# Re-ordering of start-up transposes, modulation units 14–15 and the pooling-stage scratch rows in the two-layer backbone

A Trainium2 kernel in raw Bass, reviewed for correctness before it was run.

## The reference

~~~python
import math
import jax, jax.numpy as jnp
from jax import lax
import numpy as np
D_MODEL = 1024
BATCH = 1
SEQ = 256
DEPTH = 2
GRID_W = 64
CTX_LEN = 256
N_MIXERS = 4
N_MOD = 9
D_FF = 2816
NORM_EPS = 1e-6
POOL_WINDOWS = (2, 4, 8, 16)
POOL_GROUP = D_MODEL // len(POOL_WINDOWS)
CONV_WIDTH = 31
SHORT_CONV_WIDTH = 3
RET_HEADS = 8
RET_DK_HEAD = D_MODEL // RET_HEADS
RET_DV_HEAD = 2 * RET_DK_HEAD
RET_DK = RET_HEADS * RET_DK_HEAD
RET_DV = RET_HEADS * RET_DV_HEAD
RET_CHUNK = 128
ROPE_BASE = 10000.0
ROPE_SEQ_PAIRS = RET_DK_HEAD // 8
ROPE_GRID_PAIRS = (RET_DK_HEAD // 2 - ROPE_SEQ_PAIRS) // 2
LN2 = math.log(2.0)
N_POOL_LAYERS = (DEPTH + N_MIXERS - 1) // N_MIXERS
N_CONV_LAYERS = (DEPTH + N_MIXERS - 2) // N_MIXERS
N_RET_LAYERS = (DEPTH + N_MIXERS - 3) // N_MIXERS
N_SC_LAYERS = DEPTH // N_MIXERS
CTX_LAST_LAYER = DEPTH - 1 - (DEPTH - 3) % N_MIXERS
kernel_name = 'hybrid_interleaved_diffusion_backbone'
def _rmsnorm(x, g):
    xf = x.astype(jnp.float32)
    y = xf * lax.rsqrt(jnp.mean(xf * xf, axis=-1, keepdims=True) + NORM_EPS) * g.astype(jnp.float32)
    return y.astype(x.dtype)
def _adaln_params(cvec, w, b):
    return (jax.nn.silu(cvec) @ w + b).reshape(cvec.shape[0], N_MOD, D_MODEL)
def _modulated_norm(s, g, m, k):
    return _rmsnorm(s, g) * (1.0 + m[:, 3 * k + 1, None]) + m[:, 3 * k, None]
def _gate(m, k):
    return m[:, 3 * k + 2, None]
def _swiglu(h, wg, wu, wd):
    return (jax.nn.silu(h @ wg) * (h @ wu)) @ wd
def _half_ffn(s, g, m, k, wg, wu, wd):
    h = _modulated_norm(s, g, m, k)
    return s + 0.5 * _gate(m, k) * _swiglu(h, wg, wu, wd)
def _depthwise_conv(u, w):
    pad = (w.shape[0] - 1) // 2
    return lax.conv_general_dilated(u, w[:, None, :].astype(u.dtype), window_strides=(1,),
                                    padding=[(pad, pad)], dimension_numbers=('NWC', 'WIO', 'NWC'),
                                    feature_group_count=u.shape[-1])
def _pool_mixer(h, w_grp, scale):
    B, L, _ = h.shape
    hf = h.astype(jnp.float32)
    cs = jnp.pad(jnp.cumsum(hf, axis=1), ((0, 0), (1, 0), (0, 0)))
    t = jnp.arange(L)
    groups = []
    for g, w in enumerate(POOL_WINDOWS):
        lo = jnp.clip(t - w // 2, 0, L)
        hi = jnp.clip(t + w // 2, 0, L)
        sl = slice(g * POOL_GROUP, (g + 1) * POOL_GROUP)
        csg = cs[..., sl]
        mean = (csg[:, hi] - csg[:, lo]) / (hi - lo).astype(jnp.float32)[None, :, None]
        groups.append(mean - hf[..., sl])
    p = jnp.stack(groups, axis=2).astype(h.dtype)
    y = jnp.einsum('blgc,gcd->blgd', p, w_grp).reshape(B, L, D_MODEL)
    return y * scale
def _conformer_conv(h, w_in, dw, ln_g, ln_b, w_out):
    a, b = jnp.split(h @ w_in, 2, axis=-1)
    u = _depthwise_conv(a * jax.nn.sigmoid(b), dw)
    uf = u.astype(jnp.float32)
    mu = jnp.mean(uf, axis=-1, keepdims=True)
    var = jnp.mean(jnp.square(uf - mu), axis=-1, keepdims=True)
    u = ((uf - mu) * lax.rsqrt(var + NORM_EPS) * ln_g.astype(jnp.float32) + ln_b.astype(jnp.float32)).astype(h.dtype)
    return jax.nn.silu(u) @ w_out
def _short_conv(h, w_in, conv_w, w_out):
    b, cg, u = jnp.split(h @ w_in, 3, axis=-1)
    return (b * _depthwise_conv(cg * u, conv_w)) @ w_out
def _rope_angles(p_seq, p_row, p_col):
    f_seq = ROPE_BASE ** (-jnp.arange(ROPE_SEQ_PAIRS, dtype=jnp.float32) / ROPE_SEQ_PAIRS)
    f_grid = ROPE_BASE ** (-jnp.arange(ROPE_GRID_PAIRS, dtype=jnp.float32) / ROPE_GRID_PAIRS)
    return jnp.concatenate([p_seq[:, None] * f_seq, p_row[:, None] * f_grid, p_col[:, None] * f_grid], axis=-1)
def _rope(x, ang):
    half = x.shape[-1] // 2
    cos = jnp.cos(ang)[None, :, None, :]
    sin = jnp.sin(ang)[None, :, None, :]
    x1, x2 = x[..., :half], x[..., half:]
    return jnp.concatenate([x1 * cos - x2 * sin, x1 * sin + x2 * cos], axis=-1)
def _heads(a, d):
    return a.reshape(a.shape[0], a.shape[1], RET_HEADS, d).astype(jnp.float32)
def _ret_project(h, w_in, ang, with_query):
    if not with_query:
        kv = h @ w_in[:, RET_DK:2 * RET_DK + RET_DV]
        return _rope(_heads(kv[..., :RET_DK], RET_DK_HEAD), ang), _heads(kv[..., RET_DK:], RET_DV_HEAD)
    proj = h @ w_in
    q = _rope(_heads(proj[..., :RET_DK], RET_DK_HEAD), ang) * (RET_DK_HEAD ** -0.5)
    k = _rope(_heads(proj[..., RET_DK:2 * RET_DK], RET_DK_HEAD), ang)
    v = _heads(proj[..., 2 * RET_DK:2 * RET_DK + RET_DV], RET_DV_HEAD)
    g = proj[..., 2 * RET_DK + RET_DV:]
    return k, v, q, g
def _retention_scan(q, k, v, log_gamma, s0):
    B, L, H, _ = q.shape
    dv = v.shape[-1]
    n = L // RET_CHUNK
    def chunks(a):
        return a.reshape(B, n, RET_CHUNK, H, a.shape[-1]).transpose(1, 0, 3, 2, 4)
    i = jnp.arange(RET_CHUNK, dtype=jnp.float32)
    diff = i[:, None] - i[None, :]
    lower = diff >= 0
    dmat = jnp.where(lower, jnp.exp(jnp.where(lower, diff, 0.0)[None] * log_gamma[:, None, None]), 0.0)
    q_dec = jnp.exp((i + 1.0)[None, :] * log_gamma[:, None])[:, :, None]
    k_dec = jnp.exp((RET_CHUNK - 1.0 - i)[None, :] * log_gamma[:, None])[:, :, None]
    chunk_dec = jnp.exp(RET_CHUNK * log_gamma)[:, None, None]
    def step(s, qkv):
        qc, kc, vc = qkv
        scores = jnp.einsum('bhqd,bhkd->bhqk', qc, kc) * dmat
        y = jnp.einsum('bhqk,bhkv->bhqv', scores, vc) + jnp.einsum('bhqd,bhdv->bhqv', qc * q_dec, s)
        s = s * chunk_dec + jnp.einsum('bhkd,bhkv->bhdv', kc * k_dec, vc)
        return s, y
    _, y = lax.scan(step, s0, (chunks(q), chunks(k), chunks(v)))
    return y.transpose(1, 0, 3, 2, 4).reshape(B, L, H, dv)
def _bidirectional(q, k, v, lg, s_fwd, s_bwd):
    y_f = _retention_scan(q, k, v, lg[0], s_fwd)
    y_b = _retention_scan(q[:, ::-1], k[:, ::-1], v[:, ::-1], lg[1], s_bwd)[:, ::-1]
    return y_f + y_b
def _ret_output(y, g, gn_g, w_out):
    B, L = y.shape[:2]
    mu = jnp.mean(y, axis=-1, keepdims=True)
    var = jnp.mean(jnp.square(y - mu), axis=-1, keepdims=True)
    yn = ((y - mu) * lax.rsqrt(var + NORM_EPS)).reshape(B, L, RET_DV) * gn_g.astype(jnp.float32)
    return (jax.nn.silu(g) * yn.astype(g.dtype)) @ w_out
def _retention_mixer(hx, hc, w_in, log_eps, gn_g, w_out, with_ctx_out):
    lg = jnp.log1p(-jnp.exp(log_eps.astype(jnp.float32)))
    Lx, Lc = hx.shape[1], hc.shape[1]
    rows = Lx // GRID_W
    ang_x = _rope_angles(jnp.full((Lx,), float(CTX_LEN), jnp.float32),
                         jnp.repeat(jnp.arange(rows, dtype=jnp.float32), GRID_W),
                         jnp.tile(jnp.arange(GRID_W, dtype=jnp.float32), rows))
    pc = jnp.arange(Lc, dtype=jnp.float32)
    ang_c = _rope_angles(pc, jnp.zeros_like(pc), jnp.zeros_like(pc))
    kx, vx, qx, gx = _ret_project(hx, w_in, ang_x, True)
    if with_ctx_out:
        kc, vc, qc, gc = _ret_project(hc, w_in, ang_c, True)
    else:
        kc, vc = _ret_project(hc, w_in, ang_c, False)
    s_fwd = jnp.einsum('bmhd,hm,bmhv->bhdv', kc, jnp.exp((Lc - 1.0 - pc)[None, :] * lg[0][:, None]), vc)
    s_bwd = jnp.einsum('bmhd,hm,bmhv->bhdv', kc, jnp.exp(pc[None, :] * lg[1][:, None]), vc)
    y_lat = _ret_output(_bidirectional(qx, kx, vx, lg, s_fwd, s_bwd), gx, gn_g, w_out)
    if with_ctx_out:
        zero = jnp.zeros_like(s_fwd)
        y_ctx = _ret_output(_bidirectional(qc, kc, vc, lg, zero, zero), gc, gn_g, w_out)
        return y_lat, y_ctx
    return y_lat, None
def setup_inputs(seed: int = 0) -> dict:
    key = jax.random.key(seed)
    ks = jax.random.split(key, 25)
    D = D_MODEL
    def nrm(k, shape, scale):
        return jax.random.normal(k, shape, jnp.float32) * scale
    base_log_eps = -(5.0 + jnp.arange(RET_HEADS, dtype=jnp.float32)) * LN2
    return {
        'x': nrm(ks[0], (BATCH, SEQ, D), 1.0),
        'c': nrm(ks[1], (BATCH, D), 1.0),
        'ctx': nrm(ks[2], (BATCH, CTX_LEN, D), 1.0),
        'c_ctx': nrm(ks[3], (D,), 1.0),
        'mod_w': nrm(ks[4], (DEPTH, D, N_MOD * D), 0.5 * D ** -0.5),
        'mod_b': nrm(ks[5], (DEPTH, N_MOD * D), 0.02),
        'norm_g': 1.0 + nrm(ks[6], (DEPTH, 3, D), 0.05),
        'final_g': 1.0 + nrm(ks[7], (D,), 0.05),
        'ffn_w_gate': nrm(ks[8], (DEPTH, 2, D, D_FF), D ** -0.5),
        'ffn_w_up': nrm(ks[9], (DEPTH, 2, D, D_FF), D ** -0.5),
        'ffn_w_down': nrm(ks[10], (DEPTH, 2, D_FF, D), D_FF ** -0.5),
        'pool_w': nrm(ks[11], (N_POOL_LAYERS, len(POOL_WINDOWS), POOL_GROUP, POOL_GROUP), POOL_GROUP ** -0.5),
        'pool_scale': 1.0 + nrm(ks[12], (N_POOL_LAYERS, D), 0.1),
        'conv_w_in': nrm(ks[13], (N_CONV_LAYERS, D, 2 * D), D ** -0.5),
        'conv_dw': nrm(ks[14], (N_CONV_LAYERS, CONV_WIDTH, D), CONV_WIDTH ** -0.5),
        'conv_ln_g': 1.0 + nrm(ks[15], (N_CONV_LAYERS, D), 0.05),
        'conv_ln_b': nrm(ks[16], (N_CONV_LAYERS, D), 0.02),
        'conv_w_out': nrm(ks[17], (N_CONV_LAYERS, D, D), D ** -0.5),
        'ret_w_in': nrm(ks[18], (N_RET_LAYERS, D, 2 * RET_DK + 2 * RET_DV), D ** -0.5),
        'ret_log_eps': base_log_eps[None, None, :] + nrm(ks[19], (N_RET_LAYERS, 2, RET_HEADS), 0.1),
        'ret_gn_g': 1.0 + nrm(ks[20], (N_RET_LAYERS, RET_DV), 0.05),
        'ret_w_out': nrm(ks[21], (N_RET_LAYERS, RET_DV, D), RET_DV ** -0.5),
        'sc_w_in': nrm(ks[22], (N_SC_LAYERS, D, 3 * D), D ** -0.5),
        'sc_conv': nrm(ks[23], (N_SC_LAYERS, SHORT_CONV_WIDTH, D), SHORT_CONV_WIDTH ** -0.5),
        'sc_w_out': nrm(ks[24], (N_SC_LAYERS, D, D), D ** -0.5),
    }
def reference(x, c, ctx, c_ctx, mod_w, mod_b, norm_g, final_g, ffn_w_gate, ffn_w_up, ffn_w_down,
              pool_w, pool_scale, conv_w_in, conv_dw, conv_ln_g, conv_ln_b, conv_w_out,
              ret_w_in, ret_log_eps, ret_gn_g, ret_w_out, sc_w_in, sc_conv, sc_w_out):
    for i in range(DEPTH):
        kind, j = i % N_MIXERS, i // N_MIXERS
        ctx_live = i <= CTX_LAST_LAYER
        ctx_full = i < CTX_LAST_LAYER
        m_x = _adaln_params(c, mod_w[i], mod_b[i])
        m_c = _adaln_params(c_ctx[None], mod_w[i], mod_b[i]) if ctx_live else None
        ffn1 = (ffn_w_gate[i, 0], ffn_w_up[i, 0], ffn_w_down[i, 0])
        x = _half_ffn(x, norm_g[i, 0], m_x, 0, *ffn1)
        if ctx_live:
            ctx = _half_ffn(ctx, norm_g[i, 0], m_c, 0, *ffn1)
        hx = _modulated_norm(x, norm_g[i, 1], m_x, 1)
        hc = _modulated_norm(ctx, norm_g[i, 1], m_c, 1) if ctx_live else None
        if kind == 2:
            yx, yc = _retention_mixer(hx, hc, ret_w_in[j], ret_log_eps[j], ret_gn_g[j], ret_w_out[j], ctx_full)
        else:
            if kind == 0:
                mix = lambda h: _pool_mixer(h, pool_w[j], pool_scale[j])
            elif kind == 1:
                mix = lambda h: _conformer_conv(h, conv_w_in[j], conv_dw[j], conv_ln_g[j], conv_ln_b[j], conv_w_out[j])
            else:
                mix = lambda h: _short_conv(h, sc_w_in[j], sc_conv[j], sc_w_out[j])
            yx = mix(hx)
            yc = mix(hc) if ctx_full else None
        x = x + _gate(m_x, 1) * yx
        if ctx_full:
            ctx = ctx + _gate(m_c, 1) * yc
        ffn2 = (ffn_w_gate[i, 1], ffn_w_up[i, 1], ffn_w_down[i, 1])
        x = _half_ffn(x, norm_g[i, 2], m_x, 2, *ffn2)
        if ctx_full:
            ctx = _half_ffn(ctx, norm_g[i, 2], m_c, 2, *ffn2)
    return _rmsnorm(x, final_g)
_drawn_inputs = setup_inputs
def setup_inputs(seed=0):
    import zlib
    import numpy as np
    out = dict(_drawn_inputs(seed))
    spreads = {}
    factors = {'conv_ln_g': 5.436, 'conv_ln_b': 8.0}
    for name, (base, spread) in spreads.items():
        noise = np.random.default_rng([zlib.crc32(name.encode()), seed]).standard_normal(out[name].shape)
        drawn = base * np.exp(spread * noise) if base else spread * noise
        out[name] = __import__('jax').numpy.asarray(drawn.astype(out[name].dtype))
    for name, factor in factors.items():
        out[name] = (out[name] * factor).astype(out[name].dtype)
    return out
~~~

## The kernel before

This version passed the check below.

Parts that the change does not touch are left out, as marked.

~~~python
from contextlib import ExitStack
import concourse.bass as bass
from concourse import mybir
ALU = mybir.AluOpType
AX = mybir.AxisListType
ACT = mybir.ActivationFunctionType
F32 = mybir.dt.float32
F32R = mybir.dt.float32r
P = 128
EPS = 1e-6
POOL_WINDOWS = (2, 4, 8, 16)
PAD = 15
MOD_COLS = 512
BLK = 256
SUB = BLK // P
WARM = 16
DIAG_SLOTS = 8
SQ = 32
CONV_TILES_ON_PE = (5, 6, 7)
def backbone_kernel(nc, x, c, mod_w, mod_b, norm_g, final_g, ffn_w_gate, ffn_w_up, ffn_w_down,
                    pool_w, pool_scale, conv_w_in, conv_dw, conv_ln_g, conv_ln_b, conv_w_out, out):
    _, L, D = x.shape
    DEPTH, _, _, FF = ffn_w_gate.shape
    TAPS = conv_dw.shape[1]
    KT = D // P
    NB = FF // BLK
    NC = D // BLK
    PAIRS = KT // 2
    N_MOD = mod_w.shape[2] // D
    MOD_UNITS = N_MOD * D // MOD_COLS
    MOD_SUB = MOD_COLS // P
    WIDTH = L + 2 * PAD
    REACH = P + max(POOL_WINDOWS) // 2
    LOOPS = (NB - 3) // 2
    assert DEPTH == 2 and L == 256 and KT == 8 and NB == 11 and NC == 4 and TAPS == 2 * PAD + 1
    assert MOD_UNITS == 18
    G0 = [0, NB + 1, 2 * NB + 1, 3 * NB + 1 + NC]
    U0 = [0, NB, 2 * NB, 3 * NB + NC]
    D0 = [0, NB, 2 * NB, 3 * NB + NC]
    GC, UC, DC = 3 * NB + 1, 3 * NB, 3 * NB
    MOD_AT = [4, 16, 26, None]
    MOD_LAST = [NB - 3, NB - 2, NB - 2, -1]
    MOD_MORE = MOD_AT[0] + NB - 2
    MOD_GROUPS = [(0, 4), (4, 15), (15, 16), (16, 26), (26, 36)]
    D_LAST = D0[3] + NB - 2
    NORM_G, FINAL_G = 0, DEPTH * 3 * KT
    POOL_SC, LN_G, LN_B, MOD_B = (FINAL_G + (j + 1) * KT for j in range(4))
    DW = MOD_B + DEPTH * N_MOD * KT
    N_COLS = DW + TAPS * KT
    with ExitStack() as ctx:
        def sb(name, shape, dt=F32):
            return ctx.enter_context(nc.sbuf_tensor(name, shape, dt))
        def psum(name, shape):
            return ctx.enter_context(nc.psum_tensor(name, shape, F32))
        def sem(name):
            return ctx.enter_context(nc.semaphore(name))
# ... lines 57 to 69 left out
        acc = sb("acc", [P, MOD_COLS])
        turned = sb("turned", [P, MOD_COLS])
        part = sb("part", [P, DEPTH * MOD_UNITS, MOD_COLS // SQ])
        csilu = sb("csilu", [P, KT])
        coef = sb("coef", [P, KT])
        gcoef = sb("gcoef", [P, KT])
        edge = sb("edge", [P, len(POOL_WINDOWS), 2, max(POOL_WINDOWS) // 2])
        eps = sb("eps", [P, 1])
        pool_mat = sb("pool_mat", [P, len(POOL_WINDOWS), L // P, REACH])
        mean_w = sb("mean_w", [P, P])
        ident = sb("ident", [P, P])
        x_rows = d_raw[:, 1]
        out_rows = d_raw[:, D_LAST % 2]
        conv = m_raw[:].rearrange("p a k n -> p (a k n)")[:, 0:KT * L].rearrange("p (k t) -> p k t", k=KT)
        vec_rows = scr[:, 0:5 * P].rearrange("p (r n) -> p r n", r=5)
        c_rows = scr[0:KT, 5 * P:6 * P]
        gated = scr[:, 0:512]
        prod = scr[:, 512:1024]
        sq = [scr[:, 512 * j:512 * (j + 1)] for j in range(2)]
        gather = scr[:, 1024:1024 + 2 * P - SQ]
        rstd = scr[:, 1280:1536]
        scaled = [scr[:, 1536 + 256 * j:1792 + 256 * j] for j in range(2)]
        pool_rows = [acc, turned]
        diag = scr[:, 1024:1024 + DIAG_SLOTS * P].rearrange("p (s n) -> p s n", s=DIAG_SLOTS)
        ps_g, ps_u, ps_mod, ps_stat = (psum(n, [P, 512]) for n in ("ps_g", "ps_u", "ps_mod", "ps_stat"))
        ps_d = psum("ps_d", [P, PAIRS, 512])
        CONV_BANK = dict(zip(CONV_TILES_ON_PE, (3, 2, 0)))
        c_in, vec_in, stored = sem("c_in"), sem("vec_in"), sem("stored")
        g_in, u_in = [sem("g_in0"), sem("g_in1")], [sem("u_in0"), sem("u_in1")]
        m_in, d_in = [sem("m_in0"), sem("m_in1")], [sem("d_in0"), sem("d_in1")]
        s_g_hi, s_g_lo, s_u_hi, s_u_lo = sem("g_hi_ready"), sem("g_lo_ready"), sem("u_hi_ready"), sem("u_lo_ready")
        s_d_hi, s_d_lo = sem("d_hi_ready"), sem("d_lo_ready")
        gu_done, d_done = sem("gu_done"), sem("d_done")
        acc_step, turned_ready, part_ready = sem("acc_step"), sem("turned_ready"), sem("part_ready")
        reduced, mcol_ready = sem("reduced"), sem("mcol_ready")
        gated_ready, prod_ready, a_hi_ready, a_lo_ready = (
            sem("gated_ready"), sem("prod_ready"), sem("a_hi_ready"), sem("a_lo_ready"))
        bank_ready, x_ready, sq_ready, stat_step = sem("bank_ready"), sem("x_ready"), sem("sq_ready"), sem("stat_step")
        root_ready, rstd_ready, coef_ready = sem("root_ready"), sem("rstd_ready"), sem("coef_ready")
        scaled_ready, operand_ready, h_hi_ready, h_lo_ready = (
            sem("scaled_ready"), sem("operand_ready"), sem("h_hi_ready"), sem("h_lo_ready"))
        consts_ready, consts_step, c_psum, xt_ready, cols_psum, cols_ready, csilu_ready = (
            sem("consts_ready"), sem("consts_step"), sem("c_psum"), sem("xt_ready"), sem("cols_psum"),
            sem("cols_ready"), sem("csilu_ready"))
        edge_ready, share_ready, rows_psum, rows_ready = (
# ... lines 115 to 129 left out
        NORM_OF_STAGE = [0, 1, 2, 3, 4, 6, 7]
        LN_NORM = 5
        FFN_STAGE = [0, 2, 3, 5]
        FFN_LAYER = [0, 0, 1, 1]
        CONSTS = 4
        POOL_CONSTS = CONSTS + len(POOL_WINDOWS) * (L // P)
# ... lines 136 to 146 left out
        VEC_LOADS = len(vec_loads)
# ... lines 148 to 158 left out
        def _(sp):
# ... lines 160 to 171 left out
            def load_d(n, i, src):
                if n >= 2:
                    sp.wait_ge(s_d_lo, n - 1 + 2 * i)
                elif n == 1:
                    sp.wait_ge(xt_ready, PAIRS)
                sp.dma_start(d_raw[:, n % 2], src).then_inc(d_in[n % 2], 16)
            def load_mod(v, i):
# ... lines 179 to 263 left out
            for n in range(PAIRS):
                sp.wait_ge(out_ready[n % 2], n // 2 + 1)
                cs = slice(n // 2 * (D // 2), (n // 2 + 1) * (D // 2))
                sp.dma_start(out_v[:, n % 2, cs], out_rows[:, n % 2, cs]).then_inc(stored, 16)
            sp.wait_ge(stored, 16 * PAIRS)
        @block.gpsimd
        def _(pool):
            nc.gpsimd.memset(ident[:], 0.0).then_inc(consts_step, 1)
            pool.wait_ge(consts_step, 1)
            nc.gpsimd.affine_select(out=ident[:], in_=ident[:], compare_op=ALU.not_equal, fill=1.0, base=0,
# ... lines 274 to 292 left out
            for g, w in enumerate(POOL_WINDOWS):
# ... lines 294 to 297 left out
                for a, at in enumerate((0, REACH - w // 2)):
                    nc.gpsimd.tensor_copy(mat[:, a, at:at + w // 2], edge[:, g, a, 0:w // 2]).then_inc(consts_step, 1)
                    step += 1
                pool.wait_ge(consts_step, step)
# ... lines 302 to 311 left out
                for a in range(L // P):
                    own = mat[:, a, (P + REACH - L) * a:(P + REACH - L) * a + P]
                    nc.gpsimd.tensor_tensor(own, own, ident[:], ALU.subtract).then_inc(consts_ready, 1)
        @block.scalar
        def _(act):
            def hi_g(n, i=0):
                act.wait_ge(g_in[n % 2], 16 * (n // 2 + 2) + 16 * i)
                if n >= 2:
                    act.wait_ge(gu_done, n - 1 + 2 * i)
                nc.scalar.activation(g_hi[:, n % 2], g_raw[:, n % 2], ACT.Copy).then_inc(s_g_hi, 1)
            def hi_u(n, i=0):
                act.wait_ge(u_in[n % 2], 16 * (n // 2 + 2) + 16 * i)
                if n >= 2:
                    act.wait_ge(gu_done, (n - 1 if n - 2 < NB else n) + 2 * i)
                nc.scalar.activation(u_hi[:, n % 2], u_raw[:, n % 2], ACT.Copy).then_inc(s_u_hi, 1)
            def hi_d(n, i=0):
                act.wait_ge(d_in[n % 2], 16 * (n // 2 + 1 + n % 2) + 16 * i)
                if n >= 2:
                    act.wait_ge(d_done, n - 1 + 2 * i)
                nc.scalar.activation(d_hi[:, n % 2], d_raw[:, n % 2], ACT.Copy).then_inc(s_d_hi, 1)
            def block_gate(f, b, i=0):
                e = NB * f + b
                act.wait_ge(gu_done, G0[f] + b + 1 + 2 * i)
                if e >= 1:
                    act.wait_ge(prod_ready, e + 2 * i)
                nc.scalar.activation(gated, ps_g[:], ACT.Silu).then_inc(gated_ready, 1)
            def block_hi(f, b, i=0):
                act.wait_ge(prod_ready, NB * f + b + 1 + 2 * i)
                if b >= 2:
                    act.wait_ge(d_done, D0[f] + b - 1 + 2 * i)
                nc.scalar.activation(a_hi[:, b % 2].rearrange("p j t -> p (j t)"), prod, ACT.Copy).then_inc(a_hi_ready, 1)
            def steady(f, b, i=0):
# ... lines 344 to 356 left out
            def norm_root(r, source, source_ready):
                nc.scalar.preload_act_table(ACT.Sqrt)
                for q in range(PAIRS):
                    act.wait_ge(*source_ready(q))
                    if q >= 2:
                        act.wait_ge(stat_step, PAIRS * r + q - 1)
                    nc.scalar.activation(sq[q % 2], source[:, 2 * q:2 * q + 2].rearrange("p k t -> p (k t)"),
                                         ACT.Square).then_inc(sq_ready, 1)
                act.wait_ge(stat_step, PAIRS * (r + 1))
                nc.scalar.activation(rstd, ps_stat[:, 0:L], ACT.Sqrt, bias=eps[:]).then_inc(root_ready, 1)
                nc.scalar.preload_act_table(ACT.Silu)
            def norm_tiles(r, shift):
                for k in range(KT):
                    act.wait_ge(scaled_ready, KT * r + k + 1)
                    nc.scalar.activation(wide[:, k, PAD:PAD + L], scaled[k % 2], ACT.Identity,
                                         scale=coef[:, k:k + 1], bias=shift[:, k:k + 1]).then_inc(operand_ready, 1)
                    nc.scalar.activation(h_hi[:, k], scaled[k % 2], ACT.Identity,
                                         scale=coef[:, k:k + 1], bias=shift[:, k:k + 1]).then_inc(h_hi_ready, 1)
            def stage(s, layer, k):
                r = NORM_OF_STAGE[s]
                norm_root(r, xs, lambda q: (x_ready, PAIRS * s + q + 1))
                m = mod_at(layer, 3 * k)
                norm_tiles(r, mcol[:, m:m + KT])
            for dst, src in vec_loads:
                act.dma_start(dst, src).then_inc(vec_in, 16)
            nc.scalar.preload_act_table(ACT.Silu)
            act.wait_ge(c_psum, 1)
            nc.scalar.activation(csilu[:], ps_mod[:, 0:KT], ACT.Silu).then_inc(csilu_ready, 1)
            for q in range(PAIRS):
                act.wait_ge(xt_ready, q + 1)
                nc.scalar.activation(xs[:, 2 * q:2 * q + 2].rearrange("p k t -> p (k t)"), ps_d[:, q], ACT.Copy).then_inc(x_ready, 1)
            act.wait_ge(consts_ready, CONSTS)
            norm_root(0, xs, lambda q: (x_ready, q + 1))
            hi_g(0)
            hi_u(0)
            norm_tiles(0, mcol[:, 0:KT])
            hi_g(1)
            hi_u(1)
            hi_d(0)
            middle(0)
            steady(0, NB - 2)
            block_gate(0, NB - 1)
            block_hi(0, NB - 1)
            hi_g(NB + 1)
            stage(1, 0, 1)
            hi_u(NB + 1)
            hi_d(NB)
            norm_root(2, xs, lambda q: (x_ready, PAIRS * 2 + q + 1))
            hi_g(NB + 2)
            norm_tiles(2, mcol[:, mod_at(0, 6):mod_at(0, 6) + KT])
            middle(1)
            for b in (NB - 2, NB - 1):
                steady(1, b)
            stage(3, 1, 0)
            middle(2)
            for b in (NB - 2, NB - 1):
                steady(2, b)
            stage(4, 1, 1)
            nc.scalar.preload_act_table(ACT.Sigmoid)
            act.wait_ge(h_lo_ready, KT * 5)
            n = [0]
            def diag_tap(upto):
                while n[0] < upto:
                    if n[0] >= DIAG_SLOTS:
                        act.wait_ge(diag_used, n[0] - DIAG_SLOTS + 1)
                    col = DW + n[0] % TAPS * KT + CONV_TILES_ON_PE[n[0] // TAPS]
                    nc.scalar.activation(diag[:, n[0] % DIAG_SLOTS], ident[:], ACT.Copy,
                                         scale=cols[:, col:col + 1]).then_inc(diag_ready, 1)
                    n[0] += 1
            for b in range(NC):
                act.wait_ge(gu_done, GC + b + 1)
                if b >= 1:
                    act.wait_ge(glu_ready, 2 * b)
                src = ps_u[:] if b % 2 == 0 else ps_d[:, 1]
                nc.scalar.activation(gated, src, ACT.Sigmoid).then_inc(glu_gate_ready, 1)
# ... lines 432 to 438 left out
            for j, t in enumerate(CONV_TILES_ON_PE):
                diag_tap(min(TAPS * (j + 1) + DIAG_SLOTS, TAPS * len(CONV_TILES_ON_PE)))
                act.wait_ge(diag_used, TAPS * (j + 1))
                nc.scalar.activation(conv[:, t], ps_d[:, CONV_BANK[t], 0:L], ACT.Copy).then_inc(conv_ready, 1)
            hi_g(G0[3])
            hi_u(U0[3])
            norm_root(LN_NORM, conv, lambda q: (centred, q + 1))
            for k in range(KT):
                act.wait_ge(scaled_ready, KT * LN_NORM + k + 1)
                nc.scalar.activation(wide[:, k, PAD:PAD + L], scaled[k % 2], ACT.Silu, scale=cols[:, LN_G + k:LN_G + k + 1],
                                     bias=cols[:, LN_B + k:LN_B + k + 1]).then_inc(operand_ready, 1)
                act.wait_ge(operand_ready, KT * LN_NORM + k + 1)
                nc.scalar.activation(h_hi[:, k], wide[:, k, PAD:PAD + L], ACT.Copy).then_inc(h_hi_ready, 1)
            hi_d(DC + 2)
# ... lines 453 to 465 left out
            for k in range(KT):
                act.wait_ge(scaled_ready, KT * r + k + 1)
                nc.scalar.activation(wide[:, k, PAD:PAD + L], scaled[k % 2], ACT.Copy,
                                     scale=cols[:, FINAL_G + k:FINAL_G + k + 1]).then_inc(operand_ready, 1)
            for n in (1, 3):
                act.wait_ge(out_psum, n + 1)
                nc.scalar.activation(out_rows[:, n % 2, n // 2 * 512:n // 2 * 512 + 512], ps_d[:, n], ACT.Copy).then_inc(out_ready[1], 1)
        @block.vector
        def _(dve):
            def lo_g(n, i=0):
                dve.wait_ge(s_g_hi, n + 1 + 2 * i)
                dve.tensor_tensor(g_lo[:, n % 2], g_raw[:, n % 2], f32(g_hi[:, n % 2]), ALU.subtract).then_inc(s_g_lo, 1)
            def lo_u(n, i=0):
                dve.wait_ge(s_u_hi, n + 1 + 2 * i)
                dve.tensor_tensor(u_lo[:, n % 2], u_raw[:, n % 2], f32(u_hi[:, n % 2]), ALU.subtract).then_inc(s_u_lo, 1)
            def lo_d(n, i=0):
                dve.wait_ge(s_d_hi, n + 1 + 2 * i)
                dve.tensor_tensor(d_lo[:, n % 2], d_raw[:, n % 2], f32(d_hi[:, n % 2]), ALU.subtract).then_inc(s_d_lo, 1)
            def mod_step(v, k, i=0):
                raw = {1: g_raw, 2: u_raw}.get(v, m_raw)
                arrived = {1: g_in, 2: u_in}.get(v, m_in)
                h = k // 4
                if k % 4 == 0:
                    dve.wait_ge(arrived[h], (16 * (v - 1) if v >= 3 else 16) + 32 * i)
                wk = raw[:, h].rearrange("p k n -> p (k n)")[:, (k % 4) * MOD_COLS:(k % 4 + 1) * MOD_COLS]
                if k == 0:
                    if v >= 1:
                        dve.wait_ge(turned_ready, v + 2 * i)
                    dve.tensor_scalar(acc[:], wk, csilu[:, 0:1], None, ALU.mult).then_inc(acc_step, 1)
                else:
                    dve.wait_ge(acc_step, 8 * v + k + 16 * i)
                    dve.scalar_tensor_tensor(out=acc[:], in0=wk, scalar=csilu[:, k:k + 1], in1=acc[:],
                                             op0=ALU.mult, op1=ALU.add).then_inc(acc_step, 1)
            def mod_turn(v, i=0):
                dve.wait_ge(acc_step, 8 * v + 8 + 16 * i)
                if v >= 1:
                    dve.wait_ge(part_ready, v + 2 * i)
                dve.transpose(turned[:], acc[:]).then_inc(turned_ready, 1)
            def mod_sum(v, i=0):
                dve.wait_ge(turned_ready, v + 1 + 2 * i)
                dve.tensor_reduce(part[:, bass.ds(unit_at(v) + 2 * i, 1)], turned[:].rearrange("p (m q) -> p m q", q=SQ),
                                  AX.X, ALU.add).then_inc(part_ready, 1)
            def mod_unit(v):
                for k in range(KT):
                    mod_step(v, k)
                mod_turn(v)
                mod_sum(v)
            def mod_out(group):
                first, end = MOD_GROUPS[group]
                dve.wait_ge(reduced, group + 1)
                dve.tensor_tensor(mcol[:, first * MOD_SUB:end * MOD_SUB], ps_mod[:, 0:(end - first) * MOD_SUB],
                                  cols[:, MOD_B + first * MOD_SUB:MOD_B + end * MOD_SUB], ALU.add).then_inc(mcol_ready, 1)
            def block_out(f, b, i=0):
                e = NB * f + b
                dve.wait_ge(gated_ready, e + 1 + 2 * i)
                if e >= 1:
                    dve.wait_ge(a_lo_ready, e + 2 * i)
                dve.tensor_tensor(prod, gated, ps_u[:], ALU.mult).then_inc(prod_ready, 1)
                dve.wait_ge(a_hi_ready, e + 1 + 2 * i)
                dve.tensor_tensor(a_lo[:, b % 2].rearrange("p j t -> p (j t)"), prod,
                                  f32(a_hi[:, b % 2].rearrange("p j t -> p (j t)")), ALU.subtract).then_inc(a_lo_ready, 1)
            def steady(f, b, i=0):
                block_out(f, b, i)
                last = MOD_AT[f] + b - 1 if MOD_AT[f] and 1 <= b <= MOD_LAST[f] + 1 else None
                this = MOD_AT[f] + b if b <= MOD_LAST[f] else None
                if last is not None:
                    mod_turn(last, i)
                lo_g(G0[f] + b + 2, i)
                if last is not None:
                    mod_sum(last, i)
                if this is not None:
                    mod_step(this, 0, i)
                lo_u(U0[f] + b + 2, i)
                if this is not None:
                    mod_step(this, 1, i)
                lo_d(D0[f] + b + 1, i)
                if this is not None:
                    for k in range(2, KT):
                        mod_step(this, k, i)
                if (f, b) == (0, NB - 2):
                    mod_unit(MOD_MORE)
                    mod_unit(MOD_MORE + 1)
            def middle(f):
                steady(f, 0)
                with dve.Fori(0, LOOPS) as i:
                    steady(f, 1, i)
                    steady(f, 2, i)
            def norm_coef(s, layer, k):
                g = NORM_G + (layer * 3 + k) * KT
                m = mod_at(layer, 3 * k + 1)
                dve.scalar_tensor_tensor(out=coef[:], in0=mcol[:, m:m + KT], scalar=1.0, in1=cols[:, g:g + KT],
                                         op0=ALU.add, op1=ALU.mult).then_inc(coef_ready, 1)
            def residual(s, wait, gate):
                for q in range(PAIRS):
                    dve.wait_ge(*wait(q))
                    for k in (2 * q, 2 * q + 1):
# ... lines 562 to 565 left out
                dve.wait_ge(root_ready, r + 1)
                dve.reciprocal(rstd, rstd).then_inc(rstd_ready, 1)
                dve.wait_ge(rstd_ready, r + 1)
            def scale_tile(r, k, source):
                if k >= 2:
                    if r in (NORM_OF_STAGE[6], LN_NORM):
                        dve.wait_ge(operand_ready, KT * r + k - 1)
                    else:
                        dve.wait_ge(h_hi_ready, KT * r + k - 1)
                dve.tensor_tensor(scaled[k % 2], source[:, k], rstd, ALU.mult).then_inc(scaled_ready, 1)
            def pool_copy(g):
                dve.wait_ge(rows_psum, g + 1)
                if g == 0:
                    dve.wait_ge(turned_ready, MOD_GROUPS[2][1])
                elif g == 1:
                    dve.wait_ge(part_ready, MOD_GROUPS[2][1])
                else:
                    dve.wait_ge(bank_ready, 3 + g - 1)
                dve.tensor_copy(pool_rows[g % 2][:], (ps_g, ps_u)[g % 2][:]).then_inc(rows_ready, 1)
            def norm_tiles(r):
                for k in range(KT):
                    scale_tile(r, k, xs)
                    if k >= 1:
                        norm_lo(r, k - 1)
                    if r == 1 and k in (4, 6):
                        pool_copy(k // 2 - 2)
                norm_lo(r, KT - 1)
            def norm_lo(r, k):
                dve.wait_ge(h_hi_ready, KT * r + k + 1)
                dve.tensor_tensor(h_lo[:, k], wide[:, k, PAD:PAD + L], f32(h_hi[:, k]), ALU.subtract).then_inc(h_lo_ready, 1)
            def stage_norm(s):
                norm_rstd(NORM_OF_STAGE[s])
                norm_tiles(NORM_OF_STAGE[s])
            def half_gate(layer, k):
                m = mod_at(layer, 3 * k + 2)
                dve.tensor_scalar(gcoef[:], mcol[:, m:m + KT], 0.5, None, ALU.mult).then_inc(coef_ready, 1)
            def ffn_bank(f):
                k = [0, 2, 3, 5][f]
                return lambda q: (bank_ready, 3 * k + q + 1) if q < PAIRS - 1 else (d_done, D0[f] + NB)
            dve.wait_ge(edge_ready, 2 * len(POOL_WINDOWS))
            dve.reciprocal(edge[:], edge[:]).then_inc(share_ready, 1)
            dve.wait_ge(csilu_ready, 1)
            mod_unit(0)
            mod_unit(1)
            dve.wait_ge(cols_psum, 1)
            dve.tensor_copy(cols[:], ps_u[:, 0:N_COLS]).then_inc(cols_ready, 1)
            mod_unit(2)
            norm_rstd(0)
            mod_unit(3)
            lo_g(0)
            mod_out(0)
            dve.wait_ge(mcol_ready, 1)
            dve.wait_ge(cols_ready, 1)
            norm_coef(0, 0, 0)
            dve.wait_ge(coef_ready, 1)
            norm_tiles(0)
            lo_u(0)
            lo_g(1)
            lo_u(1)
            lo_d(0)
            middle(0)
            steady(0, NB - 2)
            block_out(0, NB - 1)
            mod_unit(MOD_MORE + 2)
            mod_out(1)
            dve.wait_ge(mcol_ready, 2)
            norm_coef(1, 0, 1)
            half_gate(0, 0)
            dve.wait_ge(coef_ready, 3)
            residual(1, ffn_bank(0), gcoef)
            stage_norm(1)
            mod_out(2)
            pool_copy(2)
            pool_copy(3)
            m = mod_at(0, 5)
            dve.tensor_tensor(gcoef[:], mcol[:, m:m + KT], cols[:, POOL_SC:POOL_SC + KT], ALU.mult).then_inc(coef_ready, 1)
            dve.wait_ge(mcol_ready, 3)
            norm_coef(2, 0, 2)
            dve.wait_ge(coef_ready, 5)
            residual(2, lambda q: (bank_ready, 3 + q + 1) if q < PAIRS - 1 else (gu_done, NB + 1), gcoef)
            lo_g(NB + 1)
            lo_u(NB + 1)
            stage_norm(2)
            lo_d(NB)
            lo_g(NB + 2)
            middle(1)
            for b in (NB - 2, NB - 1):
                steady(1, b)
            mod_out(3)
            dve.wait_ge(mcol_ready, 4)
            norm_coef(3, 1, 0)
            half_gate(0, 2)
            dve.wait_ge(coef_ready, 7)
            residual(3, ffn_bank(1), gcoef)
            stage_norm(3)
            middle(2)
            for b in (NB - 2, NB - 1):
                steady(2, b)
            mod_out(4)
            dve.wait_ge(mcol_ready, 5)
            norm_coef(4, 1, 1)
            half_gate(1, 0)
            dve.wait_ge(coef_ready, 9)
            residual(4, ffn_bank(2), gcoef)
            stage_norm(4)
# ... lines 671 to 676 left out
            taps_done = [0]
            def taps(tiles, first, end):
                if first == 0:
                    dve.wait_ge(glu_ready, max(tiles) + 1)
# ... lines 681 to 722 left out
            norm_coef(5, 1, 2)
            dve.wait_ge(coef_ready, 10)
            m = mod_at(1, 5)
            residual(5, lambda q: (bank_ready, 3 * 4 + q + 1) if q < PAIRS - 1 else (d_done, DC + NC), mcol[:, m:m + KT])
# ... lines 727 to 733 left out
            half_gate(1, 2)
            dve.wait_ge(coef_ready, 11)
            residual(6, ffn_bank(3), gcoef)
            r = NORM_OF_STAGE[6]
# ... lines 738 to 745 left out
        def _(pe):
# ... lines 747 to 750 left out
            def gate_up(g, u, lo_from, i=0, banks=None):
# ... lines 752 to 759 left out
                for n, (k, todo) in enumerate(order):
# ... lines 761 to 764 left out
                    for dst, hi, lo, slot in todo:
                        for j in range(SUB):
                            mm = mm3(dst[:, j * L:(j + 1) * L], hi[:, slot, k, j * P:(j + 1) * P],
                                     lo[:, slot, k, j * P:(j + 1) * P], h_hi[:, k], h_lo[:, k],
                                     start=(k == 0 and j == 0), stop=(k == KT - 1))
                mm.then_inc(gu_done, 1)
            def ffn_block(f, b, i=0):
                e = NB * f + b
                if e >= 1:
                    pe.wait_ge(prod_ready, e + 2 * i)
                gate_up(G0[f] + b, U0[f] + b, KT * NORM_OF_STAGE[FFN_STAGE[f]] if b == 0 else None, i)
            def mod_reduce(group):
                first, end = MOD_GROUPS[group]
                pe.wait_ge(part_ready, end)
                if group >= 1:
                    pe.wait_ge(mcol_ready, group)
                for m in range(P // SQ):
                    sums = part[:, first:end].rearrange("p v (j m) -> p m (v j)", m=P // SQ)[:, m]
                    mm = pe.matmul(ps_mod[:, 0:(end - first) * MOD_SUB], gather[:, P - SQ - SQ * m:2 * P - SQ - SQ * m],
                                   sums, start=(m == 0), stop=(m == P // SQ - 1), skip_group_check=True)
                mm.then_inc(reduced, 1)
            def down_unit(d, first, m_hi, m_lo, tiles, i=0, stop=False):
                for j in range(SUB):
                    for k in tiles:
# ... lines 789 to 792 left out
            def last_down(d, m_hi, m_lo, group=None):
                for q in range(PAIRS):
                    mm = down_unit(d, False, m_hi, m_lo, (2 * q, 2 * q + 1), stop=True)
                    mm.then_inc(bank_ready if q < PAIRS - 1 else d_done, 1)
                    if q == 0 and group is not None:
                        mod_reduce(group)
# ... lines 799 to 810 left out
            def ffn(f):
# ... lines 812 to 817 left out
                if f == 0:
                    mod_reduce(1)
                ffn_down(f, NB - 1)
            def stat(r):
                for q in range(PAIRS):
                    pe.wait_ge(sq_ready, PAIRS * r + q + 1)
                    for k in (0, 1):
                        mm = pe.matmul(ps_stat[:, 0:L], mean_w[:], sq[q % 2][:, k * L:(k + 1) * L],
                                       start=(q == 0 and k == 0), stop=(q == PAIRS - 1 and k == 1), skip_group_check=True)
                    mm.then_inc(stat_step, 1)
            def keep_clock():
                for n in range(WARM):
                    pe.matmul(ps_g[:, 0:P], mean_w[:], mean_w[:], start=True, stop=True, skip_group_check=True)
            pe.wait_ge(consts_ready, 1)
            pe.wait_ge(c_in, 16)
            pe.transpose(ps_mod[:, 0:KT], c_rows, ident[0:KT, 0:KT]).then_inc(c_psum, 1)
            pe.wait_ge(vec_in, 16 * VEC_LOADS)
            at = 0
            for r, n in enumerate((MOD_B, N_MOD * KT, N_MOD * KT, TAPS * KT // 2, TAPS * KT // 2)):
                mm = pe.transpose(ps_u[:, at:at + n], vec_rows[0:n, r, :], ident[0:n, 0:n])
                at += n
            mm.then_inc(cols_psum, 1)
            pe.wait_ge(d_in[1], 16)
            for q in range(PAIRS):
                for k in (0, 1):
                    for a in range(L // P):
                        mm = pe.transpose(ps_d[:, q, k * L + a * P:k * L + (a + 1) * P],
                                          x_rows[:, a, (2 * q + k) * P:(2 * q + k + 1) * P], ident[:])
                mm.then_inc(xt_ready, 1)
            pe.wait_ge(consts_ready, CONSTS)
            stat(0)
            mod_reduce(0)
            ffn(0)
            stat(1)
            keep_clock()
            mod_reduce(2)
            pe.wait_ge(s_g_lo, NB + 1)
            slot = NB % 2
            pe.wait_ge(prod_ready, NB)
            pe.wait_ge(consts_ready, POOL_CONSTS)
            def pool_product(g):
                pe.wait_ge(h_lo_ready, KT * 1 + 2 * g + 2)
                if g >= 2:
                    pe.wait_ge(rows_ready, g - 1)
                for a in range(L // P):
                    for j in range(SUB):
                        at = slice(P * a, P * (a + 1))
                        mm = mm3((ps_g, ps_u)[g % 2][:, a * BLK:(a + 1) * BLK], h_hi[:, 2 * g + j, at], h_lo[:, 2 * g + j, at],
                                 g_hi[:, slot, 2 * g + j], g_lo[:, slot, 2 * g + j], start=(a == 0 and j == 0), stop=(j == SUB - 1))
                mm.then_inc(rows_psum, 1)
            def pool_tokens(g):
                pe.wait_ge(rows_ready, g + 1)
                for m in range(SUB):
                    for a in range(L // P):
                        reach = slice(m * L + (L - REACH) * a, m * L + (L - REACH) * a + REACH)
                        mm = pe.matmul(ps_d[:, g, reach], pool_rows[g % 2][:, a * BLK + m * P:a * BLK + (m + 1) * P],
                                       pool_mat[:, g, a], start=(m == 0 and a == 0), stop=(a == L // P - 1), skip_group_check=True)
                mm.then_inc(bank_ready if g < PAIRS - 1 else gu_done, 1)
            pool_product(0)
            pool_product(1)
            pool_tokens(0)
            pool_product(2)
            pool_tokens(1)
            pool_product(3)
            pool_tokens(2)
            pool_tokens(3)
            stat(2)
            keep_clock()
            for f in (1, 2):
                ffn(f)
                stat(NORM_OF_STAGE[f + 2])
                keep_clock()
            for b in range(NC):
                if b >= 2:
                    pe.wait_ge(glu_ready, 2 * (b - 1))
                gate_up(GC + b, UC + b, KT * 4 if b == 0 else None, banks=None if b % 2 == 0 else (ps_d[:, 0], ps_d[:, 1]))
            n = 0
            for t in CONV_TILES_ON_PE:
                pe.wait_ge(glu_ready, t + 1)
                for w in range(TAPS):
                    pe.wait_ge(diag_ready, n + 1)
                    mm = pe.matmul(ps_d[:, CONV_BANK[t], 0:L], diag[:, n % DIAG_SLOTS], wide[:, t, w:w + L],
                                   start=(w == 0), stop=(w == TAPS - 1), skip_group_check=True)
                    mm.then_inc(diag_used, 1)
                    n += 1
            for n, k in enumerate((0, 1) + CONV_TILES_ON_PE + (2, 3, 4)):
                if k in CONV_TILES_ON_PE:
                    pe.wait_ge(conv_ready, CONV_TILES_ON_PE.index(k) + 1)
                else:
                    pe.wait_ge(tap_step, TAPS * 2 - 1 + k if k < 2 else TAPS * 5 - 4 + k)
                mm = pe.matmul(ps_mod[:, 0:L], mean_w[:], conv[:, k], start=(n == 0), stop=(n == KT - 1), skip_group_check=True)
            mm.then_inc(mu_ready, 1)
            stat(LN_NORM)
            keep_clock()
# ... lines 912 to 924 left out
            for n in range(PAIRS):
                a, half = n % 2, n // 2
                for k in range(KT // 2):
                    dt = half * (KT // 2) + k
                    pe.wait_ge(operand_ready, KT * r + dt + 1)
                    mm = pe.transpose(ps_d[:, n, k * P:(k + 1) * P], wide[:, dt, PAD + a * P:PAD + (a + 1) * P], ident[:])
                mm.then_inc(out_psum, 1)
_INS = ['x', 'c', 'mod_w', 'mod_b', 'norm_g', 'final_g', 'ffn_w_gate', 'ffn_w_up', 'ffn_w_down', 'pool_w',
        'pool_scale', 'conv_w_in', 'conv_dw', 'conv_ln_g', 'conv_ln_b', 'conv_w_out']
def kernel(**inputs):
# ... lines 935 to 941 left out
    for name in _INS:
        a = _np.ascontiguousarray(inputs[name])
        arrays[f"in_{name}_dram"] = a
        args.append(nc.dram_tensor(f"in_{name}_dram", a.shape, _mybir.dt.from_np(a.dtype), kind="ExternalInput").ap())
    x = inputs['x']
    out = nc.dram_tensor("out_0_dram", x.shape, _mybir.dt.from_np(_np.dtype(x.dtype)), kind="ExternalOutput").ap()
# ... lines 948 to 951 left out
~~~

## The change

The change shortens the start and the first FFN-to-pool hand-over. At start-up the tensor engine transposes x before the small parameter vectors, and the vector engine finishes modulation unit 2 before it copies `cols`. The pooling rows move out of `acc`/`turned` into free scratch, so modulation unit 15 can be split around `stage_norm(1)`. Its reduction and `mod_out(2)` then slide behind `residual(2)`, off the critical path.

~~~diff
--- before.py
+++ after.py
@@ -13,8 +13,9 @@
 MOD_COLS = 512
 BLK = 256
 SUB = BLK // P
 WARM = 16
+PRE_STEPS = 4
 DIAG_SLOTS = 8
 SQ = 32
 CONV_TILES_ON_PE = (5, 6, 7)
 def backbone_kernel(nc, x, c, mod_w, mod_b, norm_g, final_g, ffn_w_gate, ffn_w_up, ffn_w_down,
@@ -40,9 +41,9 @@
     GC, UC, DC = 3 * NB + 1, 3 * NB, 3 * NB
     MOD_AT = [4, 16, 26, None]
     MOD_LAST = [NB - 3, NB - 2, NB - 2, -1]
     MOD_MORE = MOD_AT[0] + NB - 2
-    MOD_GROUPS = [(0, 4), (4, 15), (15, 16), (16, 26), (26, 36)]
+    MOD_GROUPS = [(0, 4), (4, 14), (14, 16), (16, 26), (26, 36)]
     D_LAST = D0[3] + NB - 2
     NORM_G, FINAL_G = 0, DEPTH * 3 * KT
     POOL_SC, LN_G, LN_B, MOD_B = (FINAL_G + (j + 1) * KT for j in range(4))
     DW = MOD_B + DEPTH * N_MOD * KT
@@ -88,9 +89,9 @@
         sq = [scr[:, 512 * j:512 * (j + 1)] for j in range(2)]
         gather = scr[:, 1024:1024 + 2 * P - SQ]
         rstd = scr[:, 1280:1536]
         scaled = [scr[:, 1536 + 256 * j:1792 + 256 * j] for j in range(2)]
-        pool_rows = [acc, turned]
+        pool_rows = [scr[:, 512 * j:512 * (j + 1)] for j in range(2)]
         diag = scr[:, 1024:1024 + DIAG_SLOTS * P].rearrange("p (s n) -> p s n", s=DIAG_SLOTS)
         ps_g, ps_u, ps_mod, ps_stat = (psum(n, [P, 512]) for n in ("ps_g", "ps_u", "ps_mod", "ps_stat"))
         ps_d = psum("ps_d", [P, PAIRS, 512])
         CONV_BANK = dict(zip(CONV_TILES_ON_PE, (3, 2, 0)))
@@ -376,11 +377,11 @@
                 r = NORM_OF_STAGE[s]
                 norm_root(r, xs, lambda q: (x_ready, PAIRS * s + q + 1))
                 m = mod_at(layer, 3 * k)
                 norm_tiles(r, mcol[:, m:m + KT])
+            nc.scalar.preload_act_table(ACT.Silu)
             for dst, src in vec_loads:
                 act.dma_start(dst, src).then_inc(vec_in, 16)
-            nc.scalar.preload_act_table(ACT.Silu)
             act.wait_ge(c_psum, 1)
             nc.scalar.activation(csilu[:], ps_mod[:, 0:KT], ACT.Silu).then_inc(csilu_ready, 1)
             for q in range(PAIRS):
                 act.wait_ge(xt_ready, q + 1)
@@ -400,8 +401,9 @@
             hi_g(NB + 1)
             stage(1, 0, 1)
             hi_u(NB + 1)
             hi_d(NB)
+            act.wait_ge(gu_done, NB + 1)
             norm_root(2, xs, lambda q: (x_ready, PAIRS * 2 + q + 1))
             hi_g(NB + 2)
             norm_tiles(2, mcol[:, mod_at(0, 6):mod_at(0, 6) + KT])
             middle(1)
@@ -504,10 +506,10 @@
             def mod_sum(v, i=0):
                 dve.wait_ge(turned_ready, v + 1 + 2 * i)
                 dve.tensor_reduce(part[:, bass.ds(unit_at(v) + 2 * i, 1)], turned[:].rearrange("p (m q) -> p m q", q=SQ),
                                   AX.X, ALU.add).then_inc(part_ready, 1)
-            def mod_unit(v):
-                for k in range(KT):
+            def mod_unit(v, first=0):
+                for k in range(first, KT):
                     mod_step(v, k)
                 mod_turn(v)
                 mod_sum(v)
             def mod_out(group):
@@ -543,9 +545,8 @@
                     for k in range(2, KT):
                         mod_step(this, k, i)
                 if (f, b) == (0, NB - 2):
                     mod_unit(MOD_MORE)
-                    mod_unit(MOD_MORE + 1)
             def middle(f):
                 steady(f, 0)
                 with dve.Fori(0, LOOPS) as i:
                     steady(f, 1, i)
@@ -574,15 +575,11 @@
                         dve.wait_ge(h_hi_ready, KT * r + k - 1)
                 dve.tensor_tensor(scaled[k % 2], source[:, k], rstd, ALU.mult).then_inc(scaled_ready, 1)
             def pool_copy(g):
                 dve.wait_ge(rows_psum, g + 1)
-                if g == 0:
-                    dve.wait_ge(turned_ready, MOD_GROUPS[2][1])
-                elif g == 1:
-                    dve.wait_ge(part_ready, MOD_GROUPS[2][1])
-                else:
+                if g >= 2:
                     dve.wait_ge(bank_ready, 3 + g - 1)
-                dve.tensor_copy(pool_rows[g % 2][:], (ps_g, ps_u)[g % 2][:]).then_inc(rows_ready, 1)
+                dve.tensor_copy(pool_rows[g % 2], (ps_g, ps_u)[g % 2][:]).then_inc(rows_ready, 1)
             def norm_tiles(r):
                 for k in range(KT):
                     scale_tile(r, k, xs)
                     if k >= 1:
@@ -606,11 +603,11 @@
             dve.reciprocal(edge[:], edge[:]).then_inc(share_ready, 1)
             dve.wait_ge(csilu_ready, 1)
             mod_unit(0)
             mod_unit(1)
+            mod_unit(2)
             dve.wait_ge(cols_psum, 1)
             dve.tensor_copy(cols[:], ps_u[:, 0:N_COLS]).then_inc(cols_ready, 1)
-            mod_unit(2)
             norm_rstd(0)
             mod_unit(3)
             lo_g(0)
             mod_out(0)
@@ -625,27 +622,31 @@
             lo_d(0)
             middle(0)
             steady(0, NB - 2)
             block_out(0, NB - 1)
-            mod_unit(MOD_MORE + 2)
+            mod_unit(MOD_MORE + 1)
             mod_out(1)
             dve.wait_ge(mcol_ready, 2)
             norm_coef(1, 0, 1)
             half_gate(0, 0)
             dve.wait_ge(coef_ready, 3)
             residual(1, ffn_bank(0), gcoef)
+            for k in range(PRE_STEPS):
+                mod_step(MOD_MORE + 2, k)
             stage_norm(1)
-            mod_out(2)
             pool_copy(2)
             pool_copy(3)
+            mod_unit(MOD_MORE + 2, PRE_STEPS)
             m = mod_at(0, 5)
             dve.tensor_tensor(gcoef[:], mcol[:, m:m + KT], cols[:, POOL_SC:POOL_SC + KT], ALU.mult).then_inc(coef_ready, 1)
+            dve.wait_ge(coef_ready, 4)
+            residual(2, lambda q: (bank_ready, 3 + q + 1) if q < PAIRS - 1 else (gu_done, NB + 1), gcoef)
+            lo_g(NB + 1)
+            mod_out(2)
             dve.wait_ge(mcol_ready, 3)
             norm_coef(2, 0, 2)
+            lo_u(NB + 1)
             dve.wait_ge(coef_ready, 5)
-            residual(2, lambda q: (bank_ready, 3 + q + 1) if q < PAIRS - 1 else (gu_done, NB + 1), gcoef)
-            lo_g(NB + 1)
-            lo_u(NB + 1)
             stage_norm(2)
             lo_d(NB)
             lo_g(NB + 2)
             middle(1)
@@ -830,28 +831,27 @@
                     pe.matmul(ps_g[:, 0:P], mean_w[:], mean_w[:], start=True, stop=True, skip_group_check=True)
             pe.wait_ge(consts_ready, 1)
             pe.wait_ge(c_in, 16)
             pe.transpose(ps_mod[:, 0:KT], c_rows, ident[0:KT, 0:KT]).then_inc(c_psum, 1)
-            pe.wait_ge(vec_in, 16 * VEC_LOADS)
-            at = 0
-            for r, n in enumerate((MOD_B, N_MOD * KT, N_MOD * KT, TAPS * KT // 2, TAPS * KT // 2)):
-                mm = pe.transpose(ps_u[:, at:at + n], vec_rows[0:n, r, :], ident[0:n, 0:n])
-                at += n
-            mm.then_inc(cols_psum, 1)
             pe.wait_ge(d_in[1], 16)
             for q in range(PAIRS):
                 for k in (0, 1):
                     for a in range(L // P):
                         mm = pe.transpose(ps_d[:, q, k * L + a * P:k * L + (a + 1) * P],
                                           x_rows[:, a, (2 * q + k) * P:(2 * q + k + 1) * P], ident[:])
                 mm.then_inc(xt_ready, 1)
+            pe.wait_ge(vec_in, 16 * VEC_LOADS)
+            at = 0
+            for r, n in enumerate((MOD_B, N_MOD * KT, N_MOD * KT, TAPS * KT // 2, TAPS * KT // 2)):
+                mm = pe.transpose(ps_u[:, at:at + n], vec_rows[0:n, r, :], ident[0:n, 0:n])
+                at += n
+            mm.then_inc(cols_psum, 1)
             pe.wait_ge(consts_ready, CONSTS)
             stat(0)
             mod_reduce(0)
             ffn(0)
             stat(1)
             keep_clock()
-            mod_reduce(2)
             pe.wait_ge(s_g_lo, NB + 1)
             slot = NB % 2
             pe.wait_ge(prod_ready, NB)
             pe.wait_ge(consts_ready, POOL_CONSTS)
@@ -881,8 +881,9 @@
             pool_product(3)
             pool_tokens(2)
             pool_tokens(3)
             stat(2)
+            mod_reduce(2)
             keep_clock()
             for f in (1, 2):
                 ffn(f)
                 stat(NORM_OF_STAGE[f + 2])
~~~

## The check

The check is the build for the chip, then a run in the instruction-level simulator with its race detector on. The run must end, and the outputs must be finite and agree with the reference within bounds. The ways it can end:

A. it passes
B. a data race: two accesses to the same memory (SBUF, PSUM or DRAM) that nothing orders, a PSUM bank conflict among them
C. a semaphore race: a wait that different increments can meet, or an increment or clear that is not ordered with a wait and can change what the wait sees
D. deadlock or hang: instructions wait on each other for ever, whether the build finds the cycle, the simulator stops, or the run times out
E. NaN or inf turns up in an output or on the way
F. wrong values: finite, but they differ from the reference by more than the check allows
G. a read of memory that was never written or still holds another tile's data, or an access out of bounds
H. the build refuses the kernel: no space, an operand or instruction that the hardware rules do not allow, or a check of the builder such as low-precision accumulation
I. the chip stops the program with an error

## The review, before the run

**Start-up scratch, `scr[:, 0:640]` (least trusted).** `vec_rows = scr[:, 0:5 * P]` shares its bytes with `sq[0]` (`scr[:, 0:512]`) and `sq[1]` (`scr[:, 512:1024]`).
- The writers of `vec_rows` are the `vec_loads` DMAs, issued on the scalar queue. Its reader is PE, through `pe.transpose(ps_u[:, at:at + n], vec_rows[0:n, r, :], ...)`.
- The next writer is ACT, through the `ACT.Square` of `norm_root(0, ...)`.

Before the change, PE waited for `vec_in` and transposed the vectors. Only then did it transpose x and raise `xt_ready`. ACT's `act.wait_ge(xt_ready, q + 1)` therefore also proved that the vector rows had been loaded and read.

After the change the x transposes come first, so `xt_ready` reaches 4 before PE has even reached `pe.wait_ge(vec_in, 16 * VEC_LOADS)`. ACT's remaining waits before its first Square are these:
- `c_psum`, which covers only the c transpose.
- `xt_ready` up to 4.
- `consts_ready` at `CONSTS`, raised by GpSimd; part of that engine's code is not shown.
- `x_ready`, which here is ACT's own increment.

`stat_step` is waited on only for `q >= 2`. The q=0 Square overwrites rows r=0..3 and the q=1 Square overwrites r=4, with no edge from the PE reads. ACT never waits for `vec_in` either, so the DMA writes to the same bytes are unordered too.

Timing may hide this: four PSUM copies and a Sqrt table load precede the Squares. Nothing guarantees it, and the table load moved ahead of the vector DMAs makes those DMAs later. Neither `cols_psum` nor `cols_ready` is waited on by ACT here.

**Pool rows in `scr[:, 0:1024]`.** These alias `sq`, `gated` and `prod`.
- `pool_copy(0)` runs after `norm_rstd(1)` has waited for `root_ready`, which follows `stat_step` 8. All stat(1) reads are therefore done.
- Copies 2 and 3 wait for `bank_ready` 4 and 5, which mark `pool_tokens` 0 and 1 as done.
- The next Square is held by the added `act.wait_ge(gu_done, NB + 1)`, raised by `pool_tokens(3)`. This is safe, and the author handled this alias of `sq` explicitly.

**`acc`/`turned`.** Unit 15 is split as steps 0–3 and 4–7. `acc_step` goes 120→124→128 and the turn waits for 128. Nothing else writes `acc` in between, now that the pool rows have left it. Safe.

**Modulation groups.**
- Group 1 needs `part_ready` 14, given by unit 13 in `steady(0, NB - 2)`.
- Group 2 needs 16, given by unit 15 before `residual(2)`.
- In natural column order, chunk 7 is units 14 and 15, both in group 2. `norm_coef(2, 0, 2)` follows the wait on `mcol_ready` 3. Chunk 6, the ACT shift, is in group 1.
- `ps_mod` reuse is guarded by `mcol_ready >= group`.

**Deadlock.** PE `mod_reduce(2)` follows `stat(2)`. That needs `x_ready` from `residual(2)`, which DVE runs before `mod_out(2)`, so there is no cycle. ACT's `gu_done` 12 wait depends on the pool copies, and those do not depend on later ACT work. The SP order is not shown. If the load of unit 16 preceded the load of g 12, `hi_g(NB + 1)` would block. The buffer for g 12 frees much earlier, so that order is unlikely.

**`coef`/`gcoef` counts.** 3 after `half_gate`, 4 after the pool gate, 5 after `norm_coef(2)`. The waits match. `coef` is rewritten only after `norm_lo(1, 7)` saw the last `h_hi_ready`.

**Start-up PSUM.** `ps_u` is read by DVE after `cols_psum`. FFN 0 overwrites it only after `h_lo_ready`, which DVE raises after that copy. Safe.

**Numerics.** The arithmetic is unchanged.

Chances: A 14%, B 74%, C 2%, D 5%, E 1%, F 2%, G 1%, H 1%, I 0%.

Forecast: B

## The result

The version failed with a data race.

~~~text
RaceCondition: Single-core race (core 0)
WRITE(scr) without proper synchronization with prior op READ(scr) which is PE instruction #18, but this WRITE is only synchronized with PE instructions through #17.
Prior Instruction I-3202 :  PE Matmult wait:S[vec_in]>=112 out=[dt.float32@ps_u_set:[[512, 128], [1, 80]]] in=[dt.float32@ident_set:[[128, 80], [1, 80]], dt.float32@scr_set:[[2048, 80], [1, 128]]] start_tensor_calc=True stop_tensor_calc=True is_transpose=True tile_size=(128, 128) tile_position=(0, 0) 
Current Instruction I-645 : ACT Activation wait:S[x_ready]>=1 out=[dt.float32@scr_set:[[2048, 128], [1, 512]]] in=[dt.float32@xs_set:[[2048, 128], [1, 512]], 0, 1, 0] func=ActivationFunctionType.Square  update:S[sq_ready]++1
~~~

## The repair

A later version passed the same check. Against the failing version:

~~~diff
--- before.py
+++ after.py
@@ -76,20 +76,20 @@
         gcoef = sb("gcoef", [P, KT])
         edge = sb("edge", [P, len(POOL_WINDOWS), 2, max(POOL_WINDOWS) // 2])
         eps = sb("eps", [P, 1])
         pool_mat = sb("pool_mat", [P, len(POOL_WINDOWS), L // P, REACH])
         mean_w = sb("mean_w", [P, P])
         ident = sb("ident", [P, P])
         x_rows = d_raw[:, 1]
         out_rows = d_raw[:, D_LAST % 2]
         conv = m_raw[:].rearrange("p a k n -> p (a k n)")[:, 0:KT * L].rearrange("p (k t) -> p k t", k=KT)
-        vec_rows = scr[:, 0:5 * P].rearrange("p (r n) -> p r n", r=5)
-        c_rows = scr[0:KT, 5 * P:6 * P]
+        vec_rows = scr[:, 1280:1280 + 5 * P].rearrange("p (r n) -> p r n", r=5)
+        c_rows = scr[0:KT, 2048 - P:2048]
         gated = scr[:, 0:512]
         prod = scr[:, 512:1024]
         sq = [scr[:, 512 * j:512 * (j + 1)] for j in range(2)]
         gather = scr[:, 1024:1024 + 2 * P - SQ]
         rstd = scr[:, 1280:1536]
         scaled = [scr[:, 1536 + 256 * j:1792 + 256 * j] for j in range(2)]
         pool_rows = [scr[:, 512 * j:512 * (j + 1)] for j in range(2)]
         diag = scr[:, 1024:1024 + DIAG_SLOTS * P].rearrange("p (s n) -> p s n", s=DIAG_SLOTS)
         ps_g, ps_u, ps_mod, ps_stat = (psum(n, [P, 512]) for n in ("ps_g", "ps_u", "ps_mod", "ps_stat"))
~~~

## Why

**The lines that cause it.** Two layouts in `scr` share bytes: `vec_rows = scr[:, 0:5 * P]` covers columns 0 to 639, and `sq = [scr[:, 512 * j:512 * (j + 1)] for j in range(2)]` covers 0 to 1023. In the version before, PE program order kept them apart. The change moved `pe.wait_ge(vec_in, 16 * VEC_LOADS)` and the five vector transposes below the x transposes, while both layouts stayed where they were.

**What ACT knew before.** PE ran the c transpose, the vector transposes, then the x transposes with `mm.then_inc(xt_ready, 1)`. ACT passes `act.wait_ge(xt_ready, q + 1)` ahead of `norm_root(0, ...)`. PE had read every vector row by the first increment of `xt_ready`, so ACT's first Square was ordered behind those reads.

**What ACT knows after.** The c transpose is one PE instruction. The x transposes number 4 × 2 × 2 = 16. Together they make 17, and `xt_ready` reaches 4 with the 17th. The first vector transpose is the 18th.
- It has `n` = `MOD_B` = 80 rows: (2 × 3 + 1 + 3) × 8. It waits for `vec_in` at 112, that is, seven loads of 16.
- The tool shows the same instruction: 80 partitions by 128 columns of `scr`, reported as "PE instruction #18".
- ACT's remaining waits before the Square at `q` = 0 are `consts_ready` at `CONSTS` and `x_ready` at 1. The second is raised by ACT's own copy and says nothing about PE's later work.

So the write is "only synchronized with PE instructions through #17", as the message says. The Square writes 512 columns from the start of `sq[0]`, over rows 0 to 3 of `vec_rows`.

The same Square is also not ordered after the DMAs issued from `vec_loads`, since ACT does not wait for `vec_in` before it. The Square at `q` = 1 overlaps row 4 in the same way. The tool stopped at its first finding, so it does not say whether it would have reported these pairs too.

**What the repair does.** The deciding line is `vec_rows = scr[:, 1280:1280 + 5 * P]...`, columns 1280 to 1919. `sq` no longer touches them. They now share bytes with `diag` (1024 to 2047), which ACT first writes after `act.wait_ge(h_lo_ready, KT * 5)`, and with `rstd` (1280 to 1535) and the two `scaled` buffers (1536 to 2047), which are also written later:
- ACT writes `rstd` after `act.wait_ge(stat_step, PAIRS * (r + 1))`, which is 4 for `r` = 0. PE raises that in `stat(0)`, after the vector transposes in program order, and those follow the `vec_in` wait.
- DVE writes `scaled` after `norm_rstd(0)`, which waits on `root_ready`, raised by that Sqrt.

An existing chain of semaphores therefore orders both the PE reads and the DMA writes. This is a cure and does not merely silence the check. The new PE order is kept; no timing is shown.

**What has nothing to do with it.** `c_rows` moved from columns 640–767 to 1920–2047. At its old place the c transpose, the first PE instruction, was already ordered by `act.wait_ge(c_psum, 1)`, and the new `vec_rows` would not have met it. By reading, moving `vec_rows` alone would be enough; that variant is not run. The pool rows in scratch, the split of unit 15, `MOD_GROUPS` and the later `mod_reduce(2)` stand unchanged in the version that passed.

**Not settled.** The lines that build `vec_loads` are left out, so the destinations of the seven loads are taken from the name and from the PE wait. No run shows which side would win the race.

## On a chip

It could do harm. The Trainium skill's "Trainium Architecture — The Big Picture" says that engines run in parallel, synchronise only through semaphores, and that unsynchronised access to the same memory is a real hazard. By the code, squares of x could be transposed into `cols` as biases and gains, or a late vector load could overwrite squares before `stat(0)` reads them; either gives wrong numbers, but whether the timing on a chip allows it is not run.

## The review in hindsight

The forecast B was right, and the review named the very pair that the tool reports. The deciding step was to ask what `xt_ready` proved before the move and after it: "`xt_ready` reaches 4 before PE has even reached `pe.wait_ge(vec_in, 16 * VEC_LOADS)`". It then went through ACT's remaining waits one by one and noted that `x_ready` is ACT's own increment, so it carries nothing about PE's later reads.

The suspicions it closed also held: pool rows, `acc`, the modulation groups and the order of `mod_reduce(2)` are unchanged in the version that passed. It also wrote "Timing may hide this"; the tool's message counts ordered instructions, so slow copies or a table load could not have closed the gap.

## What to carry to other kernels

When instructions move within one engine's stream, list every semaphore that the engine raises between the old place and the new one, and ask which waiters on other engines relied on it to cover the moved instructions too. For each buffer that the moved instructions read, find every other name for the same bytes and its next writer, then count which instruction of the reader that writer's waits reach. A wait that is met by the waiting engine's own increments alone adds no knowledge of another engine's later work. If the new order is worth keeping, moving the buffer onto bytes whose next writer already waits for later work of the reader can cure the race without a new wait; check every other name for the new bytes, and the loads that fill the buffer, in the same way.
